# A change to a kernel

A Trainium2 kernel in Tile. Each change is traced through the code before it is run; then its result is given, and at the end why.

## The inputs

From the reference program:

~~~python
D_MODEL = 1024
BATCH = 1
SEQ = 256
DEPTH = 2
N_A = DEPTH // 2
N_B = DEPTH - N_A
N_META = 16
A_EXPAND = 128
A_HEADS = D_MODEL // A_EXPAND
A_DV = D_MODEL // A_HEADS
A_CHUNK = 64
B_HEADS = 16
B_HDIM = D_MODEL // B_HEADS
Q_BLOCK = 128
FG_BIAS_INIT = 2.0
D_FF = ((8 * D_MODEL // 3 + 63) // 64) * 64
CONV_W = 3
EPS = 1e-6
N_MIXERS = 2
N_GDN_LAYERS = (DEPTH + N_MIXERS - 1) // N_MIXERS
N_MLA_LAYERS = DEPTH // N_MIXERS
GDN_HEADS = 8
GDN_HEAD_DIM = 128
GDN_KEY_DIM = GDN_HEADS * GDN_HEAD_DIM
GDN_VALUE_DIM = GDN_HEADS * GDN_HEAD_DIM
GDN_CONV = 4
GDN_CHUNK = 64
GDN_IN = 2 * GDN_KEY_DIM + 2 * GDN_VALUE_DIM + 2 * GDN_HEADS
MLA_HEADS = 8
MLA_NOPE = 128
MLA_ROPE = 64
MLA_V = 128
MLA_Q_RANK = 384
MLA_KV_RANK = 256
MLA_IN = MLA_Q_RANK + MLA_KV_RANK + MLA_ROPE
ROPE_THETA = 10000.0
D_FF_2 = ((8 * D_MODEL + 3 * 256 - 1) // (3 * 256)) * 256
N_MOD = 6
_drawn_inputs = setup_inputs
def setup_inputs(seed=0):
    out = dict(first_inputs(seed))
    for name, value in second_inputs(seed + 1).items():
        if name != "x":
            out[name + "_2"] = value
    return out
def setup_inputs(seed=0):
    import zlib
    import numpy as np
    out = dict(_drawn_inputs(seed))
    spreads = {}
    factors = {'ada_b_2': 4.253,
     'norm_mix_g_2': 7.288,
     'norm_ffn_g_2': 5.751,
     'gdn_norm_g_2': 8.0,
     'mla_q_norm_g_2': 8.0,
     'mla_kv_norm_g_2': 8.0,
     'mla_w_uq_2': 2.704}
    for name, (base, spread) in spreads.items():
        noise = np.random.default_rng([zlib.crc32(name.encode()), seed]).standard_normal(out[name].shape)
        drawn = base * np.exp(spread * noise) if base else spread * noise
        out[name] = __import__('jax').numpy.asarray(drawn.astype(out[name].dtype))
    for name, factor in factors.items():
        out[name] = (out[name] * factor).astype(out[name].dtype)
    return out
~~~

## The kernel

This version passes the check below. Parts that the changes do not touch are left out, as marked.

~~~python
import numpy as np
import concourse.bass as bass
import concourse.tile as tile
from concourse import mybir
F32 = mybir.dt.float32
F32R = mybir.dt.float32r
I32 = mybir.dt.int32
AF = mybir.ActivationFunctionType
ALU = mybir.AluOpType
AX = mybir.AxisListType
PSUM = bass.MemoryType.PSUM
P = 128
D = 1024
KD = 8
S = 256
NM = 16
T = S + NM
Q0 = NM - 2
T1 = T - Q0
DFF = 2752
DFF2 = 2816
NF1 = 22
NF2 = 22
EPS = 1e-6
FD, F2D, FMI, FMU, FGO, FGU = 5, 5, None, None, 12, (9, 14)
WARM, LATE = 8, 12
ORDER = False
LNEXP = "natural_log_exp_and_others"
LN, EXP, SILU = "natural_log", "exp_and_others", "silu_and_others"
WCH = 8
WU = 4
NBC = 2 * 8
def _r(a, n=P):
    return np.arange(a, a + n)
def _pad(ix, at=0):
    out = np.full(P, -1)
    out[at : at + len(ix)] = ix
    return out
def _stack(w, rows, cols, order):
    wp = np.zeros((w.shape[0] + 1, w.shape[1] + 1), w.dtype)
    wp[:-1, :-1] = w
    ri = np.concatenate(rows)
    ci = np.concatenate(cols)
    t = wp[np.ix_(ri, ci)].reshape(len(rows), P, len(cols), P)
    n = len(order)
    nc = -(-n // WCH)
    out = np.zeros((nc * WCH, P, P), w.dtype)
    for i, (k, m) in enumerate(order):
        out[i] = t[k, :, m, :]
    return np.ascontiguousarray(out.reshape(nc, WCH, P, P).transpose(0, 2, 1, 3)).reshape(nc, P, WCH * P)
def _order(nk, nm, g=3, late=None):
    a = 0 if late is None else nk - late
    return ([(k, m) for m in range(g) for k in range(a)] + [(k, m) for k in range(a, nk) for m in range(g)]
            + [(k, m) for m in range(g, nm) for k in range(nk)])
_K8 = [_r(128 * k) for k in range(KD)]
def _cols_seq(starts):
    return [_r(s) for s in starts]
FOX = [("k", 0), ("k", 1), ("v", 0), ("q", 0), ("q", 1)]
# ... lines 59 to 61 left out
GDN = []
# ... lines 63 to 116 left out
SPEC = _spec()
def _ada(w):
    return np.ascontiguousarray(w.T).reshape(48, P, D)
def _fm(v):
    return np.ascontiguousarray(np.asarray(v).reshape(-1, P).T)
VEC = {}
def _vec_layout():
    at = 0
    for name, n in [
        ("g", 64), ("lbl", 16), ("hn", 8), ("kvn", 8), ("fcv", 2 * 43 * 3), ("gcv", 24 * 4),
        ("nmix", 16), ("nffn", 16), ("fin", 8), ("adab", 96), ("qn", 3), ("kvn2", 2),
        ("gn", 1), ("fgb", 1), ("alog", 1), ("dtb", 1),
    ]:
        VEC[name] = (at, n)
        at += n
    return at
NV = _vec_layout()
def _vecs(i):
    out = np.zeros((P, NV), np.float32)
    def put(name, a, off=0):
        o, _ = VEC[name]
        out[: a.shape[0], o + off : o + off + a.shape[1]] = a
# ... lines 139 to 146 left out
    for l in range(2):
        for m, cc in enumerate(cols):
            put("fcv", np.ascontiguousarray(i["ffn_conv"][l][:, cc].T), (l * 43 + m) * 3)
    for s in range(3):
# ... lines 151 to 164 left out
CST = {}
def _consts():
    parts = []
    at = 0
    def add(name, a):
        nonlocal at
        full = np.zeros((P, a.shape[1]), np.float32)
        full[: a.shape[0]] = a
        CST[name] = (at, a.shape[1])
        at += a.shape[1]
        parts.append(full)
    i = np.arange(P)
    add("ident", np.eye(P))
    z = np.zeros((P, 128))
    z[:, 64] = 1.0
# ... lines 180 to 186 left out
    NEG = -1e30
# ... lines 188 to 191 left out
    seg[:, [0, 16, 80, 144, 208]] = 0.0
    add("seg", seg)
    tri = np.where(i[:, None] >= i[None], 0.0, NEG)
    add("fmA", np.concatenate([np.zeros((P, 16)), tri], 1))
    add("fmB", np.concatenate([np.zeros((P, 144)), tri], 1))
    j16 = np.arange(16)
    fm0 = np.zeros((P, 16))
    fm0[0] = np.where(j16 <= 14, 0.0, NEG)
    add("fm0", fm0)
    add("mm2", np.concatenate([np.zeros((P, 128)), tri], 1))
    add("dincl", np.where(i[:, None] <= i[None], 0.0, NEG))
    add("dstr", np.where(i[:, None] > i[None], 0.0, NEG))
    lv = []
    for s in (2, 4, 8, 16, 32, 64):
        lv.append(((i[:, None] // (2 * s) == i[None] // (2 * s)) & (i[:, None] // s < i[None] // s)) * 1.0)
    add("lev", np.concatenate(lv, 1))
    add("nlev1", ((i[:, None] // 2 == i[None] // 2) & (i[:, None] > i[None])) * -1.0)
    return np.ascontiguousarray(np.concatenate(parts, 1).astype(np.float32))
_CONST = _consts()
NC_ = _CONST.shape[1]
def host_inputs(i):
    i = {k: np.asarray(v) for k, v in i.items()}
    o = {}
    h0 = np.concatenate([i["meta_tokens"], i["x"][0]], 0)
    o["h0"] = np.ascontiguousarray(h0.T.reshape(KD, P, T).transpose(1, 0, 2))
    o["c"] = np.ascontiguousarray(i["c_2"].reshape(1, D))
    o["pos"] = np.ascontiguousarray(i["positions_2"].reshape(1, S))
    o["vec"] = _vecs(i)
    o["cst"] = _CONST
    def w(name, arr, spec=None):
        order, rows, cols = SPEC[spec or name]
        o["w_" + name] = _stack(arr, rows, cols, order)
    w("a_in", i["a_w_in"][0])
    w("a_out", i["a_w_out"][0])
    for l in range(2):
        w(f"up{l}", i["ffn_w_up"][l], "up")
        w(f"down{l}", i["ffn_w_down"][l], "down")
        w(f"f2gu{l}", np.concatenate([i["ffn_w_gate_2"][l], i["ffn_w_up_2"][l]], 1), "f2gu")
        w(f"f2d{l}", i["ffn_w_down_2"][l], "f2d")
        o[f"w_ada{l}"] = _ada(i["ada_w_2"][l])
    w("kvq", np.concatenate([i["kv_w"], i["b_w_q"][0]], 1))
    w("b_out", i["b_w_out"][0])
    w("g_in", i["gdn_w_in_2"][0])
    w("g_out", i["gdn_w_out_2"][0])
    w("m_in", i["mla_w_in_2"][0])
    w("m_uq", i["mla_w_uq_2"][0])
    w("m_ukv", i["mla_w_ukv_2"][0])
    w("m_out", i["mla_w_out_2"][0])
    return o
class K:
    def __init__(self, tc, A, out, dbg=None):
        self.tc, self.nc, self.A, self.out = tc, tc.nc, A, out
        self.dbg = dbg or (lambda name, ap: None)
    def run(self):
        tc, nc = self.tc, self.nc
        with tc.tile_pool(name="cst", bufs=1) as self.cp, \
             tc.tile_pool(name="wraw", bufs=6) as self.wrp, \
             tc.tile_pool(name="wsp", bufs=14) as self.wsp, \
             tc.tile_pool(name="act", bufs=1) as self.ap, \
             tc.tile_pool(name="tmp", bufs=2) as self.tp, \
             tc.tile_pool(name="acc", bufs=4, space=PSUM) as self.accp, \
             tc.tile_pool(name="mix", bufs=2, space=PSUM) as self.mixp:
            self.setup()
            h = self.h
            x = self.hgrn(lambda: self.raw_operands(T, lambda k: h[:, k, :], lambda k: self.v("g", 16 + k, 1)))
            x = self.conv_ffn(0, x, lambda: self.raw_operands(T, lambda k: h[:, k, :], lambda k: self.v("kvn", k, 1)))
            x = self.fox(x, lambda: self.raw_operands(T1, lambda k: h[:, k, Q0:], lambda k: self.v("g", 48 + k, 1)))
            x = self.conv_ffn(1, x, lambda: self.mod_operands(0, 0))
            x = self.gdn(x, lambda: self.mod_operands(0, 1))
            with tc.tile_pool(name="rope", bufs=1) as self.rp:
                x = self.ffn2(0, x, lambda: self.mod_operands(1, 0))
                x = self.mla(x, lambda: self.mod_operands(1, 1))
            x = self.ffn2(1, x, self.last_norm)
            self.final(x[2])
    def setup(self):
        nc = self.nc
        self.vec = self.cp.tile([P, NV], F32, name="vec")
        self.h = self.ap.tile([P, KD, T], F32, name="h")
        n = VEC["hn"][0]
        nc.sync.dma_start(self.vec[:, :n], self.A["vec"][:, :n])
        self.head = [self.wrp.tile([P, WCH * P], F32, tag="raw", name=f"raw_head{i}") for i in range(2)]
        for k in range(KD):
            nc.sync.dma_start(self.h[:, k, :], self.A["h0"][:, k, :])
            if k > 3:
                continue
            c, a = k // 2, (k % 2) * 4 * P
            nc.sync.dma_start(self.head[c][:, a : a + 4 * P], self.A["w_a_in"][c][:, a : a + 4 * P])
        self.gens, self.load, self.looked, self.late = {}, None, [], None
        self.table(LNEXP)
        self.eps, self.ones1, self.mean, self.mean128 = (
            self.cp.tile([P, n], F32, name=a) for a, n in (("eps", 1), ("ones1", 1), ("mean", P), ("mean128", P)))
        for t, x in ((self.eps, EPS), (self.ones1, 1.0), (self.mean, 1.0 / D), (self.mean128, 1.0 / 128)):
            nc.vector.memset(t, x)
        self.ident = self.const(self.cp, "ident")
        self.onecol = self.const(self.cp, "onecol")
        self.filler, self.filled = self.ada_steps(), 0
        self.cact = self.cp.tile([P, D], F32, name="cact")
    def const(self, pool, name, dt=F32, cols=None):
        o, n = CST[name]
        t = pool.tile([P, n], F32, name="c_" + name)
        self.nc.scalar.dma_start(t, self.A["cst"][:, o : o + n])
        return t
    def v(self, name, j=0, n=None):
        o, w = VEC[name]
        return self.vec[:, o + j : o + j + (n if n is not None else w - j)]
    def table(self, name):
        load = self.nc.scalar.preload_act_table_set(name)
        for i in self.looked or [self.load]:
            if i is not None:
                self.behind(load, i)
        self.load, self.looked = load, []
    def act(self, out, in_, func, **kw):
        i = self.nc.scalar.activation(out, in_, func, **kw)
        if self.load is not None:
            self.behind(i, self.load)
        self.looked.append(i)
        return i
    def behind(self, later, earlier):
        self.tc.add_manual_dep(later.ins, earlier.ins.name, mybir.DependencyInfo(
            mybir.DependencyClass.NoSync, mybir.DependencyReason.DATA), reason="table order")
    def mm(self, *a, **k):
        return self.queue(self.nc.tensor.matmul(*a, **k))
    def tr(self, *a, **k):
        return self.queue(self.nc.tensor.transpose(*a, **k))
    def queue(self, ins):
        return self.tc.keep_in_program_order(ins) if ORDER else ins
    def units(self, name, ntiles, cut):
        nc = self.nc
        src = self.A["w_" + name]
        for c in range(-(-ntiles // WCH)):
            n = min(WCH, ntiles - c * WCH)
            if self.head:
                raw = self.head.pop(0)
            else:
                raw = self.wrp.tile([P, WCH * P], F32, tag="raw", name=f"raw_{name}_{c}")
                nc.sync.dma_start(raw[:, : n * P], src[c][:, : n * P])
            for u in range(0, n, WU):
                k = min(WU, n - u)
                hi = self.wsp.tile([P, WU * P], F32R, tag="wh", name=f"wh_{name}_{c}_{u}")
                lo = self.wsp.tile([P, WU * P], F32R, tag="wl", name=f"wl_{name}_{c}_{u}")
                for t in range(k):
                    if t % cut == 0:
                        a, b = t * P, min(k, t + cut) * P
                        r = raw[:, u * P + a : u * P + b]
                        nc.scalar.copy(hi[:, a:b], r)
                        nc.vector.tensor_sub(lo[:, a:b], r, hi[:, a:b].bitcast(F32))
                    yield c * WCH + u + t, hi, lo, t * P
    def mm3(self, ps, wh, wl, xh, xl, start, stop):
        mm = self.mm
        mm(ps, wh, xh, start=start, stop=False)
        mm(ps, wh, xl, start=False, stop=False)
        mm(ps, wl, xh, start=False, stop=stop)
    def acc(self, nm):
        return self.accp.tile([P, 512], F32, tag="acc", name=nm)
    def mix(self, nm, lane=0):
        return self.mixp.tile([P, 512], F32, tag=f"mix{lane % 2}", name=nm)
    def stream(self, name, spec, x, n, done, rows=None, fill=None, pump=1, cut=4, every=4):
        order = SPEC[spec][0]
        last, first = {}, {}
        for i, (k, m) in enumerate(order):
            first.setdefault(m, i)
            last[m] = i
        ps = {}
        for i, hi, lo, at in self.units(name, len(order), cut):
            k, m = order[i]
            wh, wl = hi[:, at : at + P], lo[:, at : at + P]
            if first[m] == i:
                ps[m] = self.acc(f"ps_{name}_{m}")
            if i == LATE and self.late:
                self.late()
                self.late = None
            xh, xl = x(k, m)
            r = rows(k) if rows else P
            self.mm3(ps[m][:, : xh.shape[-1]], wh[:r], wl[:r], xh, xl, first[m] == i, last[m] == i)
            if last[m] == i:
                done(m, ps.pop(m))
            if fill and (i + 1) % (4 * fill) == 0:
                self.fill()
            if i % every == every - 1:
                self.pump(pump)
    def warm(self, x, n):
        ps = self.mix("warm", 1)
        for _ in range(n):
            self.mm(ps[:, : x.shape[-1]], self.mean, x, start=True, stop=True)
    def spawn(self, key, gen):
        self.gens[key] = gen
    def pump(self, n):
        for _ in range(min(n, len(self.gens))):
            if not self.gens:
                return
            key = next(iter(self.gens))
            self.step(key)
    def step(self, key):
        g = self.gens.pop(key)
        try:
            next(g)
        except StopIteration:
            return
        self.gens[key] = g
    def finish(self, key):
        while key in self.gens:
            self.step(key)
    def t(self, shape, tag, bufs=None, dt=F32, pool=None):
        pool = pool or self.tp
        self.uid = getattr(self, "uid", 0) + 1
        kw = {"bufs": bufs} if bufs else {}
        return pool.tile(shape, dt, tag=tag, name=f"{tag}_{self.uid}", **kw)
    def rsqrt(self, ps, out, eps=EPS, tag="rs"):
        nc = self.nc
        p, n = out.shape[0], out.shape[-1]
        a = self.t([P, T], "rs_a", 1)[:p, :n]
        self.act(a, ps, AF.Ln, bias=self.eps[:p])
        self.act(out, a, AF.Exp, scale=-0.5)
        nc.vector.scalar_tensor_tensor(a, ps, eps, out, ALU.add, ALU.mult)
        nc.vector.scalar_tensor_tensor(a, a, -0.5, out, ALU.mult, ALU.mult)
        nc.vector.scalar_tensor_tensor(out, a, 1.5, out, ALU.add, ALU.mult)
    def rsqrt_few(self, x, mul, eps, pool):
        ts, tt, stt = (getattr(self.nc.vector, n) for n in ("tensor_scalar", "tensor_mul", "scalar_tensor_tensor"))
        y, u = (self.t(list(x.shape), g, 4, pool=pool) for g in ("few_y", "few_u"))
        yi = y.bitcast(I32)
        ts(x, x, mul, eps, ALU.mult, ALU.add)
        ts(yi, x.bitcast(I32), 1, None, ALU.logical_shift_right)
        ts(yi, yi, -1, 0x5F3759DF, ALU.mult, ALU.add)
        ts(x, x, -0.5, None, ALU.mult)
        for i in range(3):
            tt(u, y, y)
            tt(u, u, x)
            stt(x if i == 2 else y, u, 1.5, y, ALU.add, ALU.mult)
    def stat(self, acc, n, out, ones=None, lane=0):
        ps = self.mix("stat", lane)
        self.mm(ps[:, :n], ones if ones is not None else self.mean, acc, start=True, stop=True)
        self.rsqrt(ps[:, :n], out)
    def split(self, hi, lo, src, scale=None):
        nc = self.nc
        if scale is None:
            nc.scalar.copy(hi, src)
            nc.vector.tensor_sub(lo, src, hi.bitcast(F32))
        else:
            nc.scalar.activation(hi, src, AF.Copy, scale=scale)
            nc.vector.scalar_tensor_tensor(lo, src, scale, hi.bitcast(F32), ALU.mult, ALU.subtract)
    def xtiles(self, n=T, tag="x"):
        xh = self.ap.tile([P, KD, T], F32R, tag=tag + "h", name=f"{tag}h_{n}")
        xl = self.ap.tile([P, KD, T], F32R, tag=tag + "l", name=f"{tag}l_{n}")
        return xh, xl
    def raw_operands(self, n, src, gain, gather=False, late=False):
        nc = self.nc
        xh, xl = self.xtiles(n) if gain else (None, None)
        R = self.t([P, T], "Rx", 2)[:, :n]
        acc = self.t([P, T], "sacc", 1)[:, :n] if gather else None
        st = {}
        def each(k):
            if gain:
                self.split(xh[:, k, :n], xl[:, k, :n], src(k), gain(k))
            sq = acc if gather and k == 0 else self.t([P, T], "sq")[:, :n]
            nc.scalar.activation(sq, src(k), AF.Square)
            if gather and 0 < k < KD - 1:
                nc.vector.tensor_add(acc, acc, sq)
            if k == (KD - 1 if gather else 0):
                st["ps"] = self.mix("stat")
            def norm():
                if gather:
                    self.mm(st["ps"][:, :n], self.mean, acc, start=True, stop=False)
                self.mm(st["ps"][:, :n], self.mean, sq, start=False, stop=True)
                self.rsqrt(st["ps"][:, :n], R)
            if k == KD - 1:
                if late:
                    self.late = norm
                else:
                    norm()
            elif not gather:
                self.mm(st["ps"][:, :n], self.mean, sq, start=(k == 0), stop=False)
        return xh, xl, R, each
    def sandwich(self, n, gain, yg):
        nc = self.nc
        acc = self.t([P, T], "sacc", 1)[:, :n]
        st = {}
        def done(m, ps):
            sq = acc if m == 0 else self.t([P, T], "sq")[:, :n]
            nc.scalar.activation(sq, ps[:, :n], AF.Square)
            nc.scalar.activation(yg[:, m, :n], ps[:, :n], AF.Copy, scale=gain(m))
            if m == KD - 1:
                st["ps"] = self.mix("stat")[:, :n]
                self.mm(st["ps"], self.mean, acc, start=True, stop=False)
                self.mm(st["ps"], self.mean, sq, start=False, stop=True)
            elif m:
                nc.vector.tensor_add(acc, acc, sq)
        def finish(h, each=lambda k: None):
            R = self.t([P, T], "R", 1)[:, :n]
            self.warm(acc, WARM)
            self.rsqrt(st["ps"], R)
            for k in range(KD):
                t = self.t([P, T], "xn")[:, :n]
                nc.vector.tensor_mul(t, yg[:, k, :n], R)
                nc.vector.tensor_add(h(k), h(k), t)
                each(k)
        return done, finish
    def hgrn(self, after):
# ... lines 489 to 492 left out
        with tc.tile_pool(name="hg", bufs=1) as hp:
            l0, l1 = self.v("lbl", 0, 8), self.v("lbl", 8, 8)
            lb = [hp.tile([P, 8], F32, name=f"lb{i}") for i in range(6)]
# ... lines 496 to 506 left out
            gmi = hp.tile([P, T], I32, name="gmi")
            seg = self.const(hp, "seg")
            ams = [hp.tile([P, T], F32, name=f"am{i}") for i in range(2)]
            nc.scalar.dma_start(ams[0], self.A["cst"][:, CST["gmask"][0] : CST["gmask"][0] + T])
            oh, ol = (hp.tile([P, KD, T], F32R, name=n) for n in ("oh", "ol"))
            Fb = hp.tile([P, KD, T], F32, name="Fb")
            Kb = hp.tile([P, KD, T], F32, name="Kb")
            st = {}
            def pre(j):
                eb, kin, ko = (self.t([P, T], g, 3, pool=hp) for g in ("eb", "kin", "ko"))
                nc.vector.tensor_tensor_scan(Fb[:, j, :], seg, Fb[:, j, :], 0.0, ALU.mult, ALU.add)
                self.act(eb, Fb[:, j, :], AF.Exp)
                self.act(kin, Fb[:, j, :], AF.Exp, scale=-1.0)
                nc.vector.tensor_mul(kin, Kb[:, j, :], kin)
                nc.vector.tensor_scalar(ko[:, :16], kin[:, :16], eb[:, 15:16], None, ALU.mult)
                e4 = eb[:, 16:].rearrange("p (c t) -> p c t", t=64)[:, :, 63:64].to_broadcast([P, 4, 64])
                nc.vector.tensor_mul(ko[:, 16:].rearrange("p (c t) -> p c t", t=64),
                                     kin[:, 16:].rearrange("p (c t) -> p c t", t=64), e4)
                er = self.t([P, T], "er", pool=hp)
                nc.vector.tensor_mul(er, eb, R)
                st[j] = [eb, kin, ko, er]
            def done(m, ps):
                ps = ps[:, :T]
# ... lines 530 to 536 left out
                if m < 8:
# ... lines 538 to 541 left out
                    nc.scalar.activation(Fb[:, j, :], tf, AF.Identity, scale=fa[:, j : j + 1], bias=fc[:, j : j + 1])
                    nc.vector.tensor_scalar(Kb[:, j, :], Fb[:, j, :], -1.0, 1.0, ALU.mult, ALU.add)
                    if m == 5:
                        tc.keep_in_program_order(nc.vector.tensor_copy(gmi, ams[0]))
                        for am in ams:
                            nc.vector.memset(am, 0.0)
                    if m == 7:
                        self.table(LN)
                        for a in range(0, 8, 4):
                            self.act(Fb[:, a : a + 4, :], Fb[:, a : a + 4, :], AF.Ln)
                        self.table(LNEXP)
                        pre(0)
                elif m < 24:
                    j, w = divmod(m - 8, 2)
                    if w == 0:
                        vi = self.t([P, T], "vi", 3, pool=hp)
                        nc.vector.tensor_mul(vi, ps, R)
                        st[j].append(vi)
                    else:
                        eb, kin, ko, er, vi = st.pop(j)
                        qin = self.t([P, T], "qin", 3, pool=hp)
                        nc.vector.tensor_mul(qin, ps, er)
                        self.spawn(("gla", j), self.gla(j, qin, vi, eb, kin, ko, ams[j % 2], gmi, Fb[:, j, :], hp))
                        if j < 7:
                            pre(j + 1)
                else:
                    j = m - 24
                    sg = self.t([P, T], "vi", 3, pool=hp)
                    nc.vector.tensor_mul(sg, ps, R)
                    st[j] = sg
                    if j < 2:
                        return
                    if j == 2:
                        self.finish(("gla", 6))
                        self.finish(("gla", 7))
                        self.table(SILU)
                    for i in (0, 1, 2) if j == 2 else (j,):
                        sg = st.pop(i)
                        self.act(sg, sg, AF.Silu)
                        nc.vector.tensor_mul(sg, sg, Fb[:, i, :])
                        self.split(oh[:, i, :], ol[:, i, :], sg)
            def x(k, m):
                if m == 0:
                    each(k)
                return xh[:, k, :], xl[:, k, :]
            self.stream("a_in", "a_in", x, T, done, fill=20)
            sd, fin = self.sandwich(T, lambda m: self.v("g", 8 + m, 1), Kb)
            self.table(LNEXP)
            self.stream("a_out", "a_out", lambda k, m: (oh[:, k, :], ol[:, k, :]), T, sd, fill=8)
            x = after()
            fin(hs, x[3])
        self.dbg("hm0", h)
        return x
    def gla(self, j, qin, vi, eb, kin, ko, am, gmi, o, hp):
        nc = self.nc
        mm = self.mm
        t = lambda tag, n=T, bufs=None: self.t([P, n], tag, bufs or 2, pool=hp)
        kT, vT = t("kT", 384), t("vT", 384)
        for src, dst in ((ko, kT), (vi, vT)):
            pt = self.mix("pt", j)
            for i, a in enumerate((0, 16, 144)):
                self.tr(pt[:, 128 * i : 128 * i + 128], src[:, a : a + 128], self.ident)
            nc.scalar.copy(dst, pt[:, :384])
        yield
        pa = self.mix("pa", j)
        for i, a in enumerate((16, 144)):
            mm(pa[:, 128 * i : 128 * i + 128], kin[:, a : a + 128], qin[:, a : a + 128], start=True, stop=True)
        mm(pa[:, 256:272], kin[:, 0:128], qin[:, 0:16], start=True, stop=True)
        pS = self.mix("pS", j)
        for i, (r, a) in enumerate(((slice(0, 16), 0), (slice(0, 64), 128), (slice(64, 128), 128), (slice(0, 64), 256))):
            d = pa[:, 272:400] if i == 2 else pS[:, 128 * i : 128 * i + 128]
            mm(d, kT[r, a : a + 128], vT[r, a : a + 128], start=True, stop=True)
        nc.vector.copy_predicated(am, gmi, pa[:, :T])
        St = t("St", 512)
        nc.scalar.copy(St[:, 0:128], pS[:, 0:128])
        for c in range(1, 4):
            dec = eb[:, 16 + 64 * c - 1 : 16 + 64 * c]
            nc.vector.scalar_tensor_tensor(St[:, 128 * c : 128 * c + 128], St[:, 128 * (c - 1) : 128 * c], dec,
                                           pa[:, 272:400] if c == 2 else pS[:, 128 * c : 128 * c + 128],
                                           ALU.mult, ALU.add)
        yield
        po = self.mix("po", j)
        mm(po[:, 0:16], vT[0:16, 0:128], am[0:16, 256:272], start=True, stop=True)
        for i in range(2):
            mm(po[:, 16 + 128 * i : 144 + 128 * i], vT[:, 128 + 128 * i : 256 + 128 * i],
               am[:, 128 * i : 128 * i + 128], start=True, stop=False, skip_group_check=True)
            for c in (2 * i, 2 * i + 1):
                a = 16 + 64 * c
                mm(po[:, a : a + 64], St[:, 128 * c : 128 * c + 128], qin[:, a : a + 64],
                   start=False, stop=True, skip_group_check=True)
        sq = t("hsq")
        nc.scalar.activation(sq, po[:, :T], AF.Square)
        yield
        R = t("hR")
        self.stat(sq, T, R, self.mean128, j)
        nc.vector.scalar_tensor_tensor(o, po[:, :T], self.v("hn", j, 1), R, ALU.mult, ALU.mult)
    def conv_ffn(self, l, x0, after=None):
        nc, tc = self.nc, self.tc
        h = self.h
        off = Q0 if l else 0
        n = T - off
        no = S if l else T
        lag = n - no
        x0h, x0l, R, _ = x0
        EARLY = 8
        with tc.tile_pool(name=f"cf{l}", bufs=1) as fp:
            ah = fp.tile([P, NF1, T], F32R, name="ah")
            al = fp.tile([P, NF1, T], F32R, name="al")
            xh = fp.tile([P, KD, T], F32R, tag="x1h", name="x1h")
            xl = fp.tile([P, KD, T], F32R, name="x1l")
            keep = {}
            def done(m, ps):
                w = lambda j: self.v("fcv", (l * 43 + m) * 3 + j, 1)
                c = self.t([P, T], "cv", 4, pool=fp)[:, :no]
                if m < EARLY:
                    u = self.t([P, T], "ue", 4, pool=fp)[:, :n]
                    nc.vector.tensor_mul(u, ps[:, :n], R)
                    ps = u
                    t = self.t([P, T], "xs")[:, :n]
                    nc.vector.tensor_mul(t, h[:, m, off:], R)
                    self.split(xh[:, m, :n], xl[:, m, :n], t, self.v("g", (l * 4 + 2) * 8 + m, 1))
                nc.scalar.activation(c, ps[:, lag : lag + no], AF.Copy, scale=w(2))
                for s in (1, 2):
                    z = max(s - lag, 0)
                    nc.vector.scalar_tensor_tensor(c[:, z:], ps[:, lag + z - s : n - s], w(2 - s), c[:, z:],
                                                   ALU.mult, ALU.add)
                if m == 0:
                    self.table(SILU)
                    s = self.t([P, T], "sl", pool=fp)[:64, :no]
                    vv = self.t([P, T], "vv", 1, pool=fp)[:64, :no]
                    self.act(s, c[:64], AF.Silu)
                    nc.scalar.copy(vv, c[64:])
                    nc.vector.tensor_mul(s, s, vv)
                    self.split(ah[:64, 0, :no], al[:64, 0, :no], s)
# ... lines 676 to 683 left out
            def x(k, m):
                return (x0h[:, k, :n], x0l[:, k, :n]) if m < EARLY else (xh[:, k, :n], xl[:, k, :n])
            self.stream(f"up{l}", "up", x, n, done)
            sd, fin = self.sandwich(no, lambda m: self.v("g", (l * 4 + 3) * 8 + m, 1),
                                    fp.tile([P, KD, T], F32, tag="x1h", name="yg"))
# ... lines 689 to 695 left out
    def fox(self, x0, after):
# ... lines 697 to 699 left out
        with tc.tile_pool(name="fx", bufs=1) as fp:
            qh = fp.tile([P, KD, T1], F32R, tag="qxh", name="qxh")
            ql = fp.tile([P, KD, T1], F32R, name="qxl")
# ... lines 703 to 706 left out
            vM = fp.tile([16, D], F32, name="vM")
            vA = fp.tile([P, D], F32, name="vA")
            vB = fp.tile([P, D], F32, name="vB")
            nsd = tc.dram_tile([16, T], F32, name="nsd")
            nq = fp.tile([P, 48], F32, name="nq")
            nn = fp.tile([16, T], F32, name="nn")
            nbs, vdone, po = {}, set(), {}
            def gates(ps):
# ... lines 715 to 726 left out
                pt = self.mix("nqt")
                for i, (a, w) in enumerate(((Q0, 128), (NM, 128), (144, 128))):
                    self.tr(pt[:, 16 * i : 16 * i + 16], nn[:, a : a + w], self.ident[:16, :16])
                nc.scalar.copy(nq, pt[:, :48])
                self.dbg("nn", nn)
            def done(m, ps):
# ... lines 733 to 736 left out
                if w == "k":
                    kf[j] = fp.tile([P, T], F32, tag=f"kf{j}", name=f"kf{j}")
# ... lines 739 to 742 left out
                elif w == "v":
                    vf = self.t([P, T], "vf", pool=fp)
                    nc.vector.tensor_mul(vf, ps[:, :T], R)
                    pt = self.mix("vt", j)
                    self.tr(pt[:16, 0:128], vf[:, 0:16], self.ident)
                    self.tr(pt[:, 128:256], vf[:, 16:144], self.ident)
                    self.tr(pt[:, 256:384], vf[:, 144:272], self.ident)
                    sl = slice(128 * j, 128 * j + 128)
                    nc.scalar.copy(vM[:, sl], pt[:16, 0:128])
                    nc.scalar.copy(vA[:, sl], pt[:, 128:256])
                    nc.scalar.copy(vB[:, sl], pt[:, 256:384])
                    vdone.add(j)
                else:
                    qf[j] = fp.tile([P, T1], F32, tag=f"qf{j}", name=f"qf{j}")
# ... lines 757 to 760 left out
            def x(k, m):
                return (qh[:, k, :], ql[:, k, :]) if m and FOX[m - 1][0] == "q" else (xh[:, k, :], xl[:, k, :])
            self.stream("kvq", "kvq", x, T, done, fill=30)
            def o(k, m):
                self.finish(("fox", 2 * k))
                self.finish(("fox", 2 * k + 1))
                return oh[k], ol[k]
            sd, fin = self.sandwich(T1, lambda m: self.v("g", 40 + m, 1),
                                    fp.tile([P, KD, T1], F32, tag="qxh", name="yg"))
# ... lines 770 to 774 left out
    def fox_head(self, hd, kf, qf, oh, ol, vM, vA, vB, nb, nq, masks, vdone, po, fp):
        nc = self.nc
        mm = self.mm
# ... lines 778 to 783 left out
        pr = []
        for i, (a, w, c, nk, mask) in enumerate(cfg):
            mm(pl[:w, c : c + nk], qf[r, a : a + w], kf[r, :nk], start=True, stop=True)
        for i, (a, w, c, nk, mask) in enumerate(cfg):
            s = self.t([P, nk], f"s{i}", 3, pool=fp)[:w]
            nc.vector.scalar_tensor_tensor(s, nb[:w, :nk], nq[:w, 16 * i + hd : 16 * i + hd + 1],
                                           pl[:w, c : c + nk], ALU.subtract, ALU.add)
            nc.vector.tensor_tensor_reduce(s, s, mask[:w, :nk], 1.0, -3e38, ALU.add, ALU.max, mx[:w, i : i + 1])
            pr.append(s)
        for i, (a, w, c, nk, mask) in enumerate(cfg):
            s = pr[i]
            nc.vector.tensor_scalar(mx[:w, i : i + 1], mx[:w, i : i + 1], -1.0, None, ALU.mult)
# ... lines 796 to 799 left out
        pt = self.mix("ptAB", hd)
        self.tr(pt[:, 0:128], pr[1][:, 16:144], self.ident)
        self.tr(pt[:, 128:256], pr[2][:, 16:144], self.ident)
        self.tr(pt[:, 256:384], pr[2][:, 144:272], self.ident)
        pm = self.mix("ptM", hd)
        self.tr(pm[:16, 0:2], pr[0], self.ident[:2, :2])
        self.tr(pm[:16, 2:130], pr[1][:, 0:16], self.ident)
        self.tr(pm[:16, 130:258], pr[2][:, 0:16], self.ident)
        pAB = self.t([P, 384], "pAB", 3, pool=fp)
        pM = self.t([16, T1], "pM", 3, pool=fp)
        nc.scalar.copy(pAB, pt[:, :384])
        nc.scalar.copy(pM, pm[:16, :T1])
        yield
        while j not in vdone:
            yield
        if hh == 0:
            po[j] = self.acc("fpo")
        sl = slice(64 * hd, 64 * hd + 64)
        mm(po[j][r, :T1], vM[:, sl], pM, start=True, stop=False, skip_group_check=True)
        mm(po[j][r, 2:T1], vA[:, sl], pAB[:, 0:256], start=False, stop=False, skip_group_check=True)
        mm(po[j][r, 130:T1], vB[:, sl], pAB[:, 256:384], start=False, stop=True, skip_group_check=True)
        if hh:
            oh[j] = fp.tile([P, T1], F32R, tag=f"kf{j}", name=f"oh{j}")
            ol[j] = fp.tile([P, T1], F32R, tag=f"qf{j}", name=f"ol{j}")
            self.split(oh[j], ol[j], po[j][:, :T1])
    def ada_steps(self):
        nc = self.nc
        self.mod = [self.cp.tile([P, 48], F32, name=f"mod{l}") for l in range(2)]
        self.gs = [[self.cp.tile([P, 8], F32, name=f"gs{l}{i}") for i in range(2)] for l in range(2)]
        for l in range(2):
            mod = self.mod[l]
            for g in range(24):
                for i in (2 * g, 2 * g + 1):
                    w = self.wrp.tile([P, WCH * P], F32, tag="raw", name=f"ada_{l}_{i}")
# ... lines 834 to 844 left out
    def fill(self, n=1):
        for _ in range(n):
            if next(self.filler, 0) is None:
                self.filled += 1
    def fill_to(self, n):
        self.fill(max(0, n - self.filled))
    def m(self, l, sec, k, n=1):
        return self.mod[l][:, 8 * sec + k : 8 * sec + k + n]
    def xs(self, k):
        return self.h[:, k, NM:]
    def gated_add(self, l, sec, each):
        self.fill_to(24 * l + 4 * sec + 4)
        def done(m, ps):
            self.nc.vector.scalar_tensor_tensor(self.xs(m), ps[:, :S], self.m(l, sec, m), self.xs(m), ALU.mult, ALU.add)
            each(m)
        return done
    def mod_operands(self, l, which):
        nc = self.nc
        self.fill_to(24 * l + (20 if which else 8))
        gs = self.gs[l][which]
        x = self.raw_operands(S, self.xs, lambda k: gs[:, k : k + 1], which or l, which or l)
        xh, xl = x[:2]
        s2 = self.t([P, 8, 2], "sh2", 1)
        for c in range(2):
            nc.vector.tensor_copy(s2[:, :, c], self.m(l, 3 * which, 0, 8))
        nc.scalar.copy(xh[:, :, S : S + 2], s2)
        nc.vector.tensor_sub(xl[:, :, S : S + 2], s2, xh[:, :, S : S + 2].bitcast(F32))
        return x
    def gdn(self, x0, after):
        nc, tc = self.nc, self.tc
        mm = self.mm
        xh, xl, R, _ = x0
        with tc.tile_pool(name="gd", bufs=1) as gp:
            q, k, oh, ol = {}, {}, {}, {}
            cst = {n: self.const(gp, n) for n in ("dincl", "dstr", "lev", "nlev1")}
            beta = gp.tile([8, S], F32, name="beta")
            gc = gp.tile([8, S], F32, name="gc")
            e128 = gp.tile([8, 2], F32, name="e128")
# ... lines 883 to 885 left out
            def gates(ps):
                b2 = gp.tile([8, 2], F32, name="b2")
# ... lines 888 to 908 left out
            def stats(g, pstat):
                lq, lk = (self.t([P, T], "xn")[:8, :S] for i in range(2))
                rows = gp.tile([P, S], F32, tag="rows", bufs=2, name=f"rows{g}")
# ... lines 912 to 916 left out
                ra = gp.tile([8, S], F32, tag="ra", bufs=2, name=f"ra{g}")
# ... lines 918 to 923 left out
                nc.vector.scalar_tensor_tensor(t, lk, -0.5, gc, ALU.mult, ALU.add)
                nc.scalar.copy(rows[64:72], t)
                nc.scalar.copy(rows[32:40], beta)
                for b in range(2):
                    sl = slice(128 * b, 128 * b + 128)
# ... lines 929 to 931 left out
                for b in range(2):
                    self.tr(pt[:, 128 * b : 128 * b + 128], rows[:, 128 * b : 128 * b + 128], self.ident)
                cols = gp.tile([P, 2, P], F32, tag="cols", bufs=2, name=f"cols{g}")
                nc.scalar.copy(cols, pt[:, :256].rearrange("p (b c) -> p b c", b=2))
                be, hb = (gp.tile([P, 2, 8], F32, tag=n, bufs=2, name=f"{n}{g}") for n in ("be", "hb"))
                self.act(be, cols[:, :, 64:72], AF.Exp)
# ... lines 938 to 940 left out
            def evac(ps):
                u = self.t([P, S], "cu", 4, pool=gp)
                sc = self.t([P, 2], "shc", 3, pool=gp)
                nc.scalar.copy(sc, ps[:, S : S + 2])
                nc.vector.tensor_mul(u, ps[:, :S], R)
                nc.scalar.activation(u, u, AF.Identity, bias=sc[:, 0:1])
                return u
            def conv(ps, dst, s):
                w = lambda j: self.v("gcv", s * 4 + j, 1)
                c, t = (self.t([P, S], n, 3, pool=gp) for n in ("cc", "ct"))
                u = evac(ps)
                nc.scalar.activation(c, u, AF.Copy, scale=w(3))
                for i in (1, 2, 3):
                    nc.vector.scalar_tensor_tensor(c[:, i:], u[:, : S - i], w(3 - i), c[:, i:], ALU.mult, ALU.add)
                self.act(t, c, AF.Tanh, scale=0.5)
                nc.vector.scalar_tensor_tensor(dst, t, 1.0, c, ALU.add, ALU.mult)
            def done(m, ps):
                w, j = GDN[m]
# ... lines 959 to 964 left out
                if w in "qk":
                    wk = int(w == "k")
                    dst = gp.tile([P, S], F32, tag=f"{w}{j}", name=f"{w}{j}")
                    (q, k)[wk][j] = dst
                    conv(ps, dst, 8 * wk + j)
                    sq = self.t([P, T], "sq")[:, :S]
                    nc.scalar.activation(sq, dst, AF.Square)
                    at = j + 32 * wk
                    def add():
                        if i == 0 and not wk:
                            st["ps"] = self.mix("gstat", 1)
                        mm(st["ps"][:64, :S], self.onecol[:, 64 - at : 128 - at], sq,
                           start=(i == 0 and not wk), stop=(i == 3 and wk == 1))
                        if i == 3 and wk:
                            stats(g, st.pop("ps"))
# ... lines 980 to 984 left out
                else:
# ... lines 986 to 989 left out
                    sc = self.t([P, 2], "shc", 3, pool=gp)
                    nc.scalar.copy(sc, ps[:, S : S + 2])
                    nc.vector.tensor_mul(sg, ps[:, :S], R)
                    self.act(sg, sg, AF.Silu, bias=sc[:, 0:1])
                    nc.vector.tensor_mul(sg, sg, q[j])
                    oh[j] = gp.tile([P, S], F32R, tag=f"k{j}", name=f"oh{j}")
                    ol[j] = gp.tile([P, S], F32R, tag=f"q{j}", name=f"ol{j}")
# ... lines 997 to 1005 left out
    def delta(self, hd, q, k, v, consts, cst, gp):
        nc = self.nc
        mm = self.mm
        dr, cols, be, hb = consts
        t = lambda tag, n, bufs=4: self.t([P, n], tag, bufs, pool=gp)
        ab = t("ab", 512)
        nc.scalar.dma_start(ab.rearrange("p (a s) -> p a s", a=2), dr[:, hd, :].partition_broadcast(P))
        A, B = ab[:, :S], ab[:, S:]
        col = lambda b, r: cols[:, b, r + hd : r + hd + 1]
        blk = lambda b, at=0: slice(at + 128 * b, at + 128 * b + 128)
        pt = self.mix("dkt", hd)
        for b in range(2):
            self.tr(pt[:, blk(b)], k[:, blk(b)], self.ident)
        for b in range(2):
            self.tr(pt[:, blk(b, 256)], v[:, blk(b)], self.ident)
        kd0, kb1, vb = t("kd0", 128), t("kb1", 128), t("vb", 256)
        nc.scalar.activation(kd0, pt[:, 0:128], AF.Copy, scale=col(0, 96))
# ... lines 1023 to 1045 left out
        U, V, Y = (t(n, 256) for n in "UVY")
        nc.vector.tensor_mul(halves(V), halves(L), b2(cst["nlev1"]))
        nc.vector.tensor_add(halves(V), halves(V), b2(self.ident))
        yield
        pt = self.mix("dU", hd)
        for b in range(2):
            self.tr(pt[:, blk(b)], V[:, blk(b)], self.ident)
        nc.scalar.copy(U, pt[:, :256])
        part = lambda a, i: a[:, :S].rearrange("p (c i s) -> p c i s", i=2, s=s)[:, :, i, :]
        for lv in range(6):
# ... lines 1056 to 1068 left out
            elif lv:
                for b in range(2):
                    self.tr(py[:, blk(b, 256)], U[:, blk(b)], self.ident)
                nc.scalar.copy(part(V, 0), part(py[:, 256:512], 0))
            s = 2 << lv
            yield
# ... lines 1075 to 1082 left out
        vn0, w1 = t("vn0", 128, 3), t("w1", 128, 3)
        nc.scalar.copy(vn0, pu[:, 0:128])
        nc.scalar.activation(w1, pu[:, 128:256], AF.Copy, scale=-1.0)
        yield
        pS = self.mix("dS", hd)
        mm(pS[:, 0:128], kd0, vn0, start=True, stop=True)
        S1 = t("S1", 128, 3)
        nc.scalar.copy(S1, pS[:, 0:128])
        yield
        pv = self.mix("dv", hd)
        mm(pv[:, 0:128], U[:, 128:256], vb[:, 128:256], start=True, stop=False)
        mm(pv[:, 0:128], w1, S1, start=False, stop=True)
        vn1 = t("vn1", 128, 3)
        nc.scalar.copy(vn1, pv[:, 0:128])
        yield
        po = self.mix("do", hd)
# ... lines 1099 to 1108 left out
        pt = self.mix("dot", hd)
        for b in range(2):
            self.tr(pt[:, blk(b)], Y[:, blk(b)], self.ident)
        nc.scalar.activation(q, pt[:, :S], AF.Copy, scale=self.v("gn"))
    def ffn2(self, l, x0, after):
        nc, tc = self.nc, self.tc
        xh, xl, R, _ = x0
        with tc.tile_pool(name=f"f2{l}", bufs=1) as fp:
            ah = fp.tile([P, NF2, S], F32R, name="ah2")
            al = fp.tile([P, NF2, S], F32R, name="al2")
            keep = {}
            def done(m, ps):
                j, w = divmod(m, 2)
                sc = self.t([P, 2], "shc", 3, pool=fp)
                nc.scalar.copy(sc, ps[:, S : S + 2])
                u = self.t([P, S], "u2", 3, pool=fp)
                nc.vector.tensor_mul(u, ps[:, :S], R)
# ... lines 1126 to 1142 left out
    def rope_tables(self):
        nc, mp = self.nc, self.rp
        invf, sgn = self.const(mp, "invf"), self.const(mp, "sgn")
        pi_ = mp.tile([P, S], I32, name="posi")
# ... lines 1147 to 1153 left out
        MAGIC = 12582912.0
        sin = mp.tile([P, S], F32, name="sin")
        cos = mp.tile([P, S], F32, name="cos")
# ... lines 1157 to 1172 left out
    def mla(self, x0, after):
        nc, tc = self.nc, self.tc
        mm = self.mm
        xh, xl, R, _ = x0
        SC = float(192 ** -0.5)
        with tc.tile_pool(name="ml", bufs=1) as mp:
# ... lines 1179 to 1181 left out
            lat = mp.tile([P, 6, S], F32, name="lat")
            lh = mp.tile([P, 5, S], F32R, name="lh")
            ll = mp.tile([P, 5, S], F32R, name="ll")
            kr = lat[:, 5, :]
            kn = mp.tile([P, 8, S], F32, name="kn")
            vt = mp.tile([P, 2, D], F32, name="vt")
            oh, ol = (mp.tile([P, KD, S], F32R, name=n) for n in ("moh", "mol"))
            Rq = mp.tile([P, S], F32, name="Rq")
            Rk = mp.tile([P, S], F32, name="Rk")
            rkt = mp.tile([P, 2], F32, name="rkt")
            def rope(dst, x):
                ps = self.mix("rp")
                mm(ps[:, :S], perm, x, start=True, stop=True)
                t = self.t([P, S], "rp_t", pool=mp)
                nc.vector.tensor_mul(t, ps[:, :S], sin)
                nc.vector.tensor_mul(dst, x, cos)
                nc.vector.tensor_add(dst, dst, t)
            def latent(a, b, gain, R_, c):
                ps = self.mix("lst")
                for i in range(a, b):
                    sq = self.t([P, T], "sq")[:, :S]
                    nc.scalar.activation(sq, lat[:, i, :], AF.Square, scale=c)
                    mm(ps[:, :S], self.onesq, sq, start=(i == a), stop=(i == b - 1))
                self.rsqrt(ps[:, :S], R_)
                for i in range(a, b):
                    self.split(lh[:, i, :], ll[:, i, :], lat[:, i, :], self.v(gain, i - a, 1))
            self.onesq = mp.tile([P, P], F32, name="onesq")
            nc.vector.memset(self.onesq, 1.0)
            def done(m, ps):
                sc = self.t([P, 2], "shc", 3, pool=mp)
                nc.scalar.copy(sc, ps[:, S : S + 2])
                u = self.t([P, S], "u2", pool=mp)
                nc.vector.tensor_mul(u, ps[:, :S], R)
# ... lines 1215 to 1220 left out
                elif m == 5:
                    rope(kr, lat[:, 5, :])
                    pt = self.mix("rkt")
                    for b in range(2):
                        self.tr(pt[:, 128 * b : 128 * b + 128], Rk[:, 128 * b : 128 * b + 128], self.ident)
                        nc.scalar.copy(rkt[:, b : b + 1], pt[:, 128 * b : 128 * b + 1])
            self.stream("m_in", "m_in", lambda k, m: (xh[:, k, : S + 2], xl[:, k, : S + 2]), S + 2, done, fill=FMI)
            order = SPEC["m_ukv"][0]
            ps = None
            pv = {}
            for i, hi, lo, at in self.units("m_ukv", len(order), 4):
                k, m = order[i]
                wh, wl = hi[:, at : at + P], lo[:, at : at + P]
                if m < 8:
                    if k == 0:
                        ps = self.acc(f"kn{m}")
                    self.mm3(ps[:, :S], wh, wl, lh[:, 3 + k, :], ll[:, 3 + k, :], k == 0, k == 1)
                    if k == 1:
                        nc.vector.tensor_mul(kn[:, m, :], ps[:, :S], Rk)
                else:
                    half, c = divmod(m - 8, 4)
                    if c == 3:
                        W = [w[:, at - 384 : at + P] for w in (hi, lo)]
                        for b in range(2):
                            if k == 0:
                                pv[b] = self.acc(f"vt{half}{b}")
                            sl = slice(128 * b, 128 * b + 128)
                            xh_, xl_ = lh[:, 3 + k, sl], ll[:, 3 + k, sl]
# ... lines 1249 to 1255 left out
            def doneq(m, ps):
                p, w = divmod(m, 3)
                u = self.t([P, S], "uq", 3, pool=mp)
                nc.vector.tensor_mul(u, ps[:, :S], Rq)
                if w == 0:
                    qr[0] = self.t([P, S], "qr", pool=mp)
                    rope(qr[0], u)
                else:
                    self.mla_head(2 * p + w - 1, u, qr[0], kn, kr, vt, mm2, oh, ol, mp)
# ... lines 1265 to 1270 left out
    def mla_head(self, hd, qn, qr, kn, kr, vt, mask, oh, ol, mp):
        nc = self.nc
        mm = self.mm
# ... lines 1274 to 1291 left out
        pt = self.mix("mpt", hd)
        self.tr(pt[:, 0:128], pr[0], self.ident)
        self.tr(pt[:, 128:256], pr[1][:, 0:128], self.ident)
        self.tr(pt[:, 256:384], pr[1][:, 128:256], self.ident)
        pT = self.t([P, 384], "mpT", pool=mp)
        nc.scalar.copy(pT, pt[:, :384])
        po = self.mix("mpo", hd)
        sl = slice(128 * hd, 128 * hd + 128)
# ... lines 1300 to 1302 left out
    def last_norm(self):
        _, _, R, each = self.raw_operands(S, self.xs, None, True)
        def scaled(k):
            each(k)
            self.nc.scalar.activation(self.xs(k), self.xs(k), AF.Copy, scale=self.v("fin", k, 1))
        return None, None, R, scaled
    def final(self, R):
        nc = self.nc
        for k in range(0, KD, 2):
            y = self.h[:, k : k + 2, NM:]
            nc.vector.tensor_mul(y, y, R.rearrange("p (o n) -> p o n", o=1).to_broadcast([P, 2, S]))
            (nc.sync, nc.scalar)[k // 2 % 2].dma_start(self.out[:, k : k + 2, :], y)
def kernel(**inputs):
    import concourse.bacc as bacc
    from concourse.bass_utils import run_bass_kernel_spmd
    nc = bacc.Bacc("TRN2", target_bir_lowering=False, num_devices=1)
    arrays, A = {}, {}
    for name, a in host_inputs(inputs).items():
        arrays[f"in_{name}"] = a
        A[name] = nc.dram_tensor(f"in_{name}", a.shape, mybir.dt.from_np(a.dtype), kind="ExternalInput").ap()
    out = nc.dram_tensor("out_0", (P, KD, S), F32, kind="ExternalOutput").ap()
    with tile.TileContext(nc) as tc:
        K(tc, A, out).run()
    r = run_bass_kernel_spmd(nc, [arrays], core_ids=[0])
# ... lines 1327 to 1329 left out
~~~

## The check

Each version is built for the chip and then run in the instruction-level simulator with its race detector on. The run must end, and the outputs must be finite and agree with the reference within bounds. A version can fail by a data race, a semaphore race, a deadlock, NaN or inf, wrong values, a read of memory that it has not written, or a refusal by the build. The simulator fills memory that was never written with NaN and refuses most reads of bytes that still belong to an earlier tile. Tile gives a tile its slot at its first write; tiles of one tag take their slots in the order in which the code first writes them, while other ready work may be reordered; a deadlock over slots is found when the kernel is built. The race detector takes semaphore waits and drains, with what follows from them, as order. Queue order serves between TensorE's matmuls and transposes, except in the row-tile case below; on another engine it does not order a compute instruction's write after an earlier compute instruction's read, whatever the distance. It also counts as data races, when nothing orders them, two engines on one PSUM bank and 32-partition quadrant, reads included; two matmuls from different row tiles of one tiling mode into one bank and quadrant; and two Pool instructions in which different Q7 cores both read or both write the same 16 partitions, the cores being counted from each operand's start partition. A wait on an engine's compute instruction covers its earlier compute instructions. Most reads of SBUF or PSUM bytes last written under another tensor's name are refused, padding included.

## Change 1, to the kernel above

~~~diff
--- before.py
+++ after.py
@@ -249,8 +249,8 @@
              tc.tile_pool(name="wsp", bufs=14) as self.wsp, \
              tc.tile_pool(name="act", bufs=1) as self.ap, \
              tc.tile_pool(name="tmp", bufs=2) as self.tp, \
-             tc.tile_pool(name="acc", bufs=4, space=PSUM) as self.accp, \
-             tc.tile_pool(name="mix", bufs=2, space=PSUM) as self.mixp:
+             tc.tile_pool(name="acc", bufs=3, space=PSUM) as self.accp, \
+             tc.tile_pool(name="mix", bufs=1, space=PSUM) as self.mixp:
             self.setup()
             h = self.h
             x = self.hgrn(lambda: self.raw_operands(T, lambda k: h[:, k, :], lambda k: self.v("g", 16 + k, 1)))
@@ -344,7 +344,7 @@
     def acc(self, nm):
         return self.accp.tile([P, 512], F32, tag="acc", name=nm)
     def mix(self, nm, lane=0):
-        return self.mixp.tile([P, 512], F32, tag=f"mix{lane % 2}", name=nm)
+        return self.mixp.tile([P, 512], F32, tag=f"mix{lane % 5}", name=nm)
     def stream(self, name, spec, x, n, done, rows=None, fill=None, pump=1, cut=4, every=4):
         order = SPEC[spec][0]
         last, first = {}, {}
~~~

### Trace

1. Hunk 1 lowers the `acc` pool from 4 to 3 buffers and the `mix` pool from 2 to 1, both in PSUM. Hunk 2 changes the tag in `mix()` from `mix{lane % 2}` to `mix{lane % 5}`. Every tile from either pool is `[P, 512]` F32, 2048 bytes per partition, one bank.

2. Space. Before: acc 4 banks, plus tags mix0 and mix1 with two slots each, 4 banks, total 8. After: acc 3 banks, plus mix0 to mix4 with one slot each, 5 banks, total 8. The Trainium skill's PSUM page gives 8 banks of 2 KiB per partition, so 16 KiB is exactly filled and nothing overflows. A refusal for space is closed by this count.

3. acc at 3. `_order(nk, nm, g=3, ...)` by its default interleaves at most three output columns, so `stream` holds up to three entries in `ps`. Whether `SPEC` passes another g is left out in `_spec`. In `mla` the m_ukv loop keeps `pv[0]` and `pv[1]`, two tiles, while the kn accumulators end at `k == 1`. In `fox_head`, `po[j] = self.acc("fpo")` is opened after the yields and is used within the two heads of a pair. Nothing certain follows from the printed lines for this pool.

4. mix at one slot per tag. The lane now decides whether two tiles may live together: equal lane means equal tag and one slot. Callers with no lane use mix0. The test is whether a second tile of a tag is needed before the first can be released.

5. The first `stat` tile. `raw_operands` in `hgrn` opens `self.mix("stat")` at k = 0 and closes it with `self.rsqrt(...)` at k = 7, inside `if m == 0: each(k)`. The gla generators are spawned only at m of 9 and above, so none occupies mix0 in between. In `sandwich`, the `stat` tile in mix0 is read by `self.rsqrt(st["ps"], R)`, after `warm`, which uses lane 1. The next `stat` in mix0 comes from `each(k)` afterwards. These close.

6. `gla(0)`, first segment: `pt = self.mix("pt", j)` is taken twice on mix0. The first pt is filled by transposes from `ko` and read by `nc.scalar.copy(dst, pt[:, :384])`. That copy needs nothing from the second pt, so the second only waits for it. This is slower, but no cycle.

7. `gla(0)`, second segment: `pa = self.mix("pa", j)` and `pS = self.mix("pS", j)` both carry tag mix0. pa is first written by `mm(pa[:, 128 * i ...` and takes the slot. pS is next written at i = 0 of the four-way loop, so that matmul must wait until pa is released. Could Tile pull pa's readers forward, as in step 6?

8. The readers of pa are `copy_predicated(am, gmi, pa[:, :T])` and, at c = 2, the `scalar_tensor_tensor` whose third operand is `pa[:, 272:400]`. That one also reads `St[:, 128:256]`, produced at c = 1 from `pS[:, 128:256]` and `St[:, 0:128]`; the latter is copied from `pS[:, 0:128]`. So pa's last reader needs two results that are read out of pS. pS needs the slot, and the slot needs pa's last reader. This is a cycle through data, which no reordering removes. The old version gave each tile its own slot: mix0 had two buffers.

9. The cycle is not limited to j = 0. For j = 3 both tiles have tag mix3, and for j = 7 both have mix2, each with one slot. Five tags separate different heads, not two tiles of one head.

10. Third segment: `po = self.mix("po", j)` stays alive until `scalar_tensor_tensor(o, po[:, :T], ..., R, ...)`. R comes from `self.stat(sq, T, R, self.mean128, j)`, which opens another mix tile of the same lane. The stat matmul needs po's slot, and po's last reader needs R from that stat. A second cycle follows.

11. `fox_head`: `ptAB` and `ptM` share lane hd, but `nc.scalar.copy(pAB, pt[:, :384])` does not depend on pm, so it can run before pm's first transpose. No cycle there. `delta` and `mla_head` are partly left out and do not alter the finding.

12. Weighing: space fits, and reuse of a slot stays ordered by Tile's waits, so no race or stale read comes first. The pa/pS cycle in the first gla head is certain on every schedule, and the po/stat cycle follows it. The forecast is a deadlock over the mix0 slot, found when the kernel is built.

Verdict before the run: it deadlocks (chance of passing: 2 in 100).

### Result

The version deadlocked.

~~~text
DeadlockException: Deadlock detected!
Tile eb_49_874 (needed by I-878, InstActivation from kernel.py::304) is waiting for a slot of tag 'eb' of pool 'hg' (bufs=3); all of that tag's slots are held by eb_19_513, eb_25_598, eb_37_742.
Tile pS_656 (needed by I-657, InstMatmult from kernel.py::313) is waiting for a slot of tag 'mix0' of pool 'mix' (bufs=1); all of that tag's slots are held by pa_652.
Tile pS_788 (needed by I-789, InstMatmult from kernel.py::313) is waiting for a slot of tag 'mix1' of pool 'mix' (bufs=1); all of that tag's slots are held by pa_784.
Tile kin_74_1139 (needed by I-1143, InstActivation from kernel.py::304) is waiting for a slot of tag 'kin' of pool 'hg' (bufs=3); all of that tag's slots are held by kin_38_743, kin_50_875, kin_62_1007.
Tile pt_892 (needed by I-893, InstMatmult from kernel.py::315) is waiting for a slot of tag 'mix2' of pool 'mix' (bufs=1); all of that tag's slots are held by pt_887.
Tile kT_53_885 (needed by I-891, InstTensorCopy from kernel.py::604) is waiting for a slot of tag 'kT' of pool 'hg' (bufs=2); all of that tag's slots are held by kT_29_621, kT_41_753.
Tile ps_a_in_19_1229 (needed by I-1230, InstMatmult from kernel.py::313) is waiting for a slot of tag 'acc' of pool 'acc' (bufs=3); all of that tag's slots are held by ps_a_in_15_965, ps_a_in_17_1097, ps_a_in_18_1167.
Tile vi_80_1211 (needed by I-1212, InstTensorTensor from kernel.py::558) is waiting for a slot of tag 'vi' of pool 'hg' (bufs=3); all of that tag's slots are held by vi_44_815, vi_56_947, vi_68_1079.
Tile wh_a_in_26_0_1663 (needed by I-1665, InstTensorCopy from kernel.py::336) is waiting for a slot of tag 'wh' of pool 'wsp' (bufs=14); all of that tag's slots are held by wh_a_in_19_0_1225, wh_a_in_19_4_1252, wh_a_in_20_0_1301, wh_a_in_20_4_1333, wh_a_in_21_0_1363, wh_a_in_21_4_1390, wh_a_in_22_0_1433, wh_a_in_22_4_1465, wh_a_in_23_0_1495, wh_a_in_23_4_1522, wh_a_in_24_0_1554, wh_a_in_24_4_1586, wh_a_in_25_0_1616, wh_a_in_25_4_1643.
[cut]
~~~

## Trying a fix

Step 8 found this fault: `pS_656` waits for `mix0` (bufs=1), held by `pa_652`; `pS_788` repeats it on `mix1`. The mix banks must be pooled. Likely the same shortage follows in acc: `fpo` beside three open columns needs four slots, so it joins mix. The message is cut.

~~~diff
--- before.py
+++ after.py
@@ -251,5 +251,5 @@
              tc.tile_pool(name="tmp", bufs=2) as self.tp, \
              tc.tile_pool(name="acc", bufs=3, space=PSUM) as self.accp, \
-             tc.tile_pool(name="mix", bufs=1, space=PSUM) as self.mixp:
+             tc.tile_pool(name="mix", bufs=5, space=PSUM) as self.mixp:
             self.setup()
             h = self.h
@@ -345,5 +345,5 @@
         return self.accp.tile([P, 512], F32, tag="acc", name=nm)
     def mix(self, nm, lane=0):
-        return self.mixp.tile([P, 512], F32, tag=f"mix{lane % 5}", name=nm)
+        return self.mixp.tile([P, 512], F32, tag="mix", name=nm)
     def stream(self, name, spec, x, n, done, rows=None, fill=None, pump=1, cut=4, every=4):
         order = SPEC[spec][0]
@@ -814,5 +814,5 @@
             yield
         if hh == 0:
-            po[j] = self.acc("fpo")
+            po[j] = self.mix("fpo", j)
         sl = slice(64 * hd, 64 * hd + 64)
         mm(po[j][r, :T1], vM[:, sl], pM, start=True, stop=False, skip_group_check=True)
~~~

One tag with five slots holds pa beside pS and po beside its stat. PSUM stays at 3 + 5 = 8 banks. The old mix total was four, so the fifth slot can carry `fpo`, and `stream` keeps acc for its three columns. The risk is a left-out line that holds more acc tiles, or long-lived mix tiles that meet under the single first-write order. Both look less likely than a pass. Chance of passing: 82 in 100.

The patched version passed the check.

The run confirms that the patched version builds and passes the check; it was not run on a chip. The five-slot tag cures the fault and gives up separate lanes: `lane` no longer chooses a slot. "The mix banks must be pooled" is too strong: separate tags for `pa` and `pS` in `gla` would also break that cycle. The `fpo` hunk is a guess at left-out lines, and no run tested it alone.

## Why change 1 failed

The rule that decides the case is that a tile's slot is freed after all its accessors. It comes from Tile, where a tile's release depends on all its accessors; the check does not state it, and the message agrees with it. Before the change, `bufs=2` gave each `mix` tag two slots, so the two tiles of one head could be held together.

On a chip. The build stops while the instructions are being ordered, so no program exists and nothing reaches a chip.

The trace in hindsight. The forecast was right, and step 8 decided it. The stop on slots settles that the cycle is met at build. It does not show the cycle of step 10 (`po` against `stat`): not run, since `pS` blocks first; the patched version has five slots under one tag there. Step 5 takes the non-gather form of `raw_operands` in `hgrn`, without the late norm, but the call in `hgrn` that returns `each` is among the left-out lines, so that reading is open. Step 3 left open what its left-out lines hold, and step 11 noted that `delta` and `mla_head` are partly left out. The patched version passes with `acc` at three slots, but with `fpo` moved to `mix`, so whether three would have served with `fpo` among them stays open.

To carry over. When a change leaves a tag fewer slots, list the tiles that are held at once under that tag, and check whether any access of a tile that holds a slot depends on the tile that must wait for one.
